# A change to a kernel

A Trainium2 kernel in Tile. Each change is traced through the code before it is run; then its result is given, and at the end why.

## The inputs

From the reference program:

~~~python
D_MODEL = 1024
BATCH = 1
SEQ = 1024
DEPTH = 2
GRID_W = 64
NA_HEAD_DIM = 64
NA_WIDTH = D_MODEL // 2
NA_HEADS = NA_WIDTH // NA_HEAD_DIM
NA_WIN_R = 8
NA_WIN_C = 16
HY_WIDTH = D_MODEL // 2
HY_SHORT = 3
HY_EMB = 33
HY_FFN = 64
HY_TARGET = 1e-2
HY_FAST_PCT = 0.3
HY_SLOW_PCT = 1.5
SG_WIDTH = D_MODEL // 2
SG_GROUPS = 8
SG_CHUNK = 128
CV_WIDTH = D_MODEL // 2
CV_KERNEL = 31
MLP_HIDDEN = 4 * D_MODEL
N_EVEN = (DEPTH + 1) // 2
N_ODD = DEPTH // 2
EPS = 1e-6
kernel_name = 'hybrid_natten_hyena_gmlp_conformer_encoder'
_first_inputs = setup_inputs
_narrow_inputs = setup_inputs
~~~

The reference program's inputs, by name, type and shape:

~~~text
x: float32 [1, 1024, 1024]
norm_g: float32 [2, 2, 1024]
ev_w_in: float32 [1, 1024, 3072]
ev_rpb: float32 [1, 8, 15, 31]
hy_conv_w: float32 [1, 3, 1536]
hy_conv_b: float32 [1, 1536]
hy_w1: float32 [1, 33, 64]
hy_b1: float32 [1, 64]
hy_w2: float32 [1, 64, 64]
hy_b2: float32 [1, 64]
hy_w3: float32 [1, 64, 64]
hy_b3: float32 [1, 64]
hy_freq: float32 [1, 64]
hy_w_out: float32 [1, 64, 1024]
hy_skip: float32 [1, 512]
ev_w_out: float32 [1, 1024, 1024]
od_w_in: float32 [1, 1024, 2048]
sg_ln_g: float32 [1, 512]
sg_ln_b: float32 [1, 512]
sg_w: float32 [1, 8, 128, 128]
sg_b: float32 [1, 8, 128]
cv_dw_w: float32 [1, 31, 512]
cv_dw_b: float32 [1, 512]
cv_ln_g: float32 [1, 512]
cv_ln_b: float32 [1, 512]
od_w_out: float32 [1, 1024, 1024]
mlp_w1: float32 [2, 1024, 4096]
mlp_w2: float32 [2, 4096, 1024]
final_g: float32 [1024]
~~~

## The kernel

This version passes the check below. Parts that the changes do not touch are left out, as marked.

~~~python
import math
from itertools import chain
from contextlib import ExitStack
import numpy as np
import concourse.bass as bass
import concourse.tile as tile
from concourse import mybir
F32 = mybir.dt.float32
F32R = mybir.dt.float32r
AF = mybir.ActivationFunctionType
ALU = mybir.AluOpType
AX = mybir.AxisListType
PSUM = bass.MemoryType.PSUM
P = 128
D = 1024
T = 1024
HB = 512
EPS = 1e-6
MASKED = -1e30
SIDE_TAPS = (12, 12, 12, 15)
LEAD = 11
CONV_SPAN = 175
NORM_LEAD = 2
SGU_SIDE = (1, 4)
RING = 2
TAP_SPAN = (34.0, 38.0, 38.0, 38.0)
MULT_ENG = lambda nc: nc.vector
GATE_ENG = lambda nc: nc.vector
V_NG = 0
V_FG = 32
V_CW = 40
V_CB = 76
V_SKIP = 88
V_DW = 92
V_DB = 216
V_CG = 220
V_CLB = 224
V_SB = 228
V_FB = 236
NV = 240
class Builder:
    def __init__(self, ctx, tc, A, out):
        self.tc, self.nc, self.A, self.out = tc, tc.nc, A, out
        nc = self.nc
        pool = lambda name, bufs, **k: ctx.enter_context(tc.tile_pool(name=name, bufs=bufs, **k))
        self.const = pool("const", 1)
        self.sm = pool("sm", 4)
        self.wr = pool("wr", 2)
        self.wp = pool("wp", 2)
        self.pp = pool("parts", 16)
        self.ar = pool("ar", 15)
        self.ps = pool("ps", 8, space=PSUM)
        self.dr = pool("dr", 1, space=bass.MemoryType.DRAM)
        self.vec = self.const.tile([P, NV], F32, name="vec")
        nc.sync.dma_start(out=self.vec, in_=A["vec"])
        self.ident = self.const.tile([P, P], F32, name="ident")
        nc.sync.dma_start(out=self.ident, in_=A["ident"])
        self.ones = self.const.tile([P, P], F32, name="ones")
        nc.vector.memset(self.ones, 1.0)
        self.zeros = self.const.tile([P, P], F32, name="zeros")
        nc.vector.memset(self.zeros, 0.0)
        self.panels = []
        self.pending = None
        self.tails, self.early = [], []
        self.wp2 = None
        self.limit, self.split_eng = 1 << 30, nc.gpsimd
        self.x0d = [self.dr.tile([P, 1024], F32, name=f"x0d{c}") for c in range(4)]
        self.w2d = [self.dr.tile([P, 1024], F32, name=f"w2d{c}") for c in range(4)]
        self.attd = [self.dr.tile([P, 1024], F32, name=f"attd{c}") for c in range(4)]
        self.ud = self.dr.tile([4, P, 2, HB], F32, name="ud")
        self.bd = [[self.dr.tile([P, 1024], F32, name=f"bd{k}{q}") for q in range(4)] for k in range(2)]
        self.hspec = [[self.dr.tile([P, 1024], F32, name=f"hs{k}{q}") for q in range(4)] for k in range(2)]
        self.raw, self.split, self.used = {}, {}, 0
        self.extra = -1
    def tx(self, dt=F32):
        return self.xp.tile([P, 1024], dt, name="tx", tag="tx")
    def tp(self):
        return self.pp.tile([P, 1024], F32R, name="tp", tag="tp")
    def t4(self, dt=F32):
        return self.ar.tile([P, 1024], dt, name="t4", tag="t4")
    def t2(self, dt=F32):
        return self.k2.tile([P, HB], dt, name="t2", tag="t2")
    def bank(self):
        return self.ps.tile([P, HB], F32, name="bank", tag="bank")
    def v(self, col, p=slice(0, P)):
        return self.vec[p, col:col + 1]
    def hi_lo(self, src, hi, lo, eng=None):
        self.nc.scalar.copy(out=hi, in_=src)
        (eng or self.nc.vector).tensor_tensor(out=lo, in0=src, in1=hi.bitcast(F32), op=ALU.subtract)
    def split4(self, src, tile=None):
        tile = tile or (lambda: self.t4(F32R))
        hi, lo = tile(), tile()
        self.hi_lo(src, hi, lo)
        return hi, lo
    def load_parts(self, src, raw, tile):
        t = raw()
        self.nc.sync.dma_start(out=t, in_=src)
        return self.split4(t, tile)
    def _load(self, i):
        if i < min(len(self.panels), self.limit) and i not in self.raw:
            r = self.wr.tile([P, 1024], F32, name="wraw", tag="wraw")
            self.nc.sync.dma_start(out=r, in_=self.panels[i])
            self.raw[i] = r
    def _split(self, i):
        if i < min(len(self.panels), self.limit) and i not in self.split:
            self._load(i)
            if i == self.extra:
                hi, lo = self.tp(), self.tp()
            else:
                pool = self.wp2 if self.wp2 is not None and i % 3 == 2 else self.wp
                hi = pool.tile([P, 1024], F32R, name="whi", tag="whi")
                lo = pool.tile([P, 1024], F32R, name="wlo", tag="wlo")
            self.hi_lo(self.raw.pop(i), hi, lo, self.split_eng)
            self.raw[i] = None
            self.split[i] = (hi, lo)
    def panel(self, ahead=1):
        i = self.used
        self.used += 1
        for k in range(i, i + 1 + ahead):
            self._split(k)
        self._load(i + 1 + ahead)
        return self.split.pop(i) if i in self.split else None
    def mm3(self, out, lhs, rhs, start, stop):
        (lh, ll), (rh, rl) = lhs, rhs
        mm = self.nc.tensor.matmul
        mm(out=out, lhsT=lh, rhs=rh, start=start, stop=False)
        mm(out=out, lhsT=lh, rhs=rl, start=False, stop=False)
        mm(out=out, lhsT=ll, rhs=rh, start=False, stop=stop)
    def inv_sqrt(self, var, n):
        nc = self.nc
        s = self.sm.tile([P, 8], F32, name="is_s", tag="is_s")
        r = self.sm.tile([P, 8], F32, name="is_r", tag="is_r")
        t = self.sm.tile([P, 8], F32, name="is_t", tag="is_t")
# ... lines 134 to 139 left out
        o = self.sm.tile([P, 8], F32, name="is_o", tag="is_o")
        nc.vector.tensor_tensor(out=o[:, :n], in0=r[:, :n], in1=t[:, :n], op=ALU.mult)
        return o
    def token_sums(self, acc, b=None, start=True, stop=True, n=8):
        b = self.bank() if b is None else b
        for j in range(n):
            self.nc.tensor.matmul(out=b[:, j:j + 1], lhsT=acc[:, j * P:(j + 1) * P], rhs=self.ones[:, 0:1],
                                  start=start and j == 0, stop=stop and j == n - 1)
        return b
    def spread_half(self, c):
        b = self.bank()
        for j in range(c.shape[1]):
            self.nc.tensor.matmul(out=b[:, j * P:(j + 1) * P], lhsT=c[:, j:j + 1].broadcast_to([P, P]),
                                  rhs=self.ident, start=True, stop=True)
        return b
    def spread(self, c, o=None):
        o = self.t4() if o is None else o
        for h in range(2):
            self.nc.scalar.copy(out=o[:, h * HB:(h + 1) * HB], in_=self.spread_half(c[:, 4 * h:4 * h + 4]))
        return o
    def rstd(self, acc, n, got):
        b = self.token_sums(acc)
        var = self.sm.tile([P, 8], F32, name="var", tag="var")
        self.nc.vector.tensor_scalar(out=var, in0=b[:, 0:8], scalar1=1.0 / n, scalar2=EPS,
                                     op0=ALU.mult, op1=ALU.add)
        got.append(self.inv_sqrt(var, 8))
        yield
        got.append(self.spread(got[0]))
        yield
    def first_panels(self, xg, acc):
        got = []
        steps = self.rstd(acc, D, got)
        def parts():
            yield xg[:2]
            next(steps)
            yield xg[:5]
            next(steps)
            yield xg
        self.two_panels(parts())
        return got
    def add_square(self, acc, x, first):
        nc = self.nc
        if first:
            nc.scalar.activation(out=acc, in_=x, func=AF.Square)
        else:
            s = self.t4()
            nc.scalar.activation(out=s, in_=x, func=AF.Square)
            nc.vector.tensor_tensor(out=acc, in0=acc, in1=s, op=ALU.add)
    def scaled_parts(self, x, gcol):
        hi, lo = self.tp(), self.tp()
        self.nc.scalar.activation(out=hi, in_=x, func=AF.Identity, scale=self.v(gcol))
        self.nc.vector.scalar_tensor_tensor(out=lo, in0=x, scalar=self.v(gcol), in1=hi.bitcast(F32),
                                            op0=ALU.mult, op1=ALU.subtract)
        return hi, lo
    def scaled_input(self):
        nc = self.nc
        xg, acc = [], self.t4()
# ... lines 197 to 207 left out
        var = self.sm.tile([P, 8], F32, name="var", tag="var")
        nc.vector.tensor_scalar(out=var, in0=b[:, 0:8], scalar1=1.0 / D, scalar2=EPS, op0=ALU.mult, op1=ALU.add)
        self.rb = self.rbp.tile([P, 1024], F32, name="rb")
# ... lines 211 to 252 left out
        res = []
# ... lines 254 to 266 left out
    def dft(self, terms, kc, evac):
        b = self.bank()
        n = 2 * len(terms)
        i = 0
        for pan, cs, x in terms:
            for rc in range(2):
                s = slice(cs * HB + rc * 256 + kc * P, cs * HB + rc * 256 + (kc + 1) * P)
                self.mm3(b, (pan[0][:, s], pan[1][:, s]),
                         (x[0][:, rc * HB:(rc + 1) * HB], x[1][:, rc * HB:(rc + 1) * HB]),
                         i == 0, i == n - 1)
                i += 1
        evac(b)
    def filters(self, st):
# ... lines 280 to 282 left out
        first = [True]
        def squares(h):
            s = self.t4()
            nc.scalar.activation(out=s, in_=h, func=AF.Square)
            if first[0]:
                nc.gpsimd.tensor_tensor(out=ss, in0=s[:, :HB], in1=s[:, HB:], op=ALU.add)
                first[0] = False
            else:
                for i in range(2):
                    nc.gpsimd.tensor_tensor(out=ss, in0=ss, in1=s[:, i * HB:(i + 1) * HB], op=ALU.add)
        re, im = slice(0, HB), slice(HB, 1024)
        b = {}
        for q in (0, 2, 1, 3):
# ... lines 296 to 306 left out
            for kc in range(2):
# ... lines 308 to 319 left out
                else:
                    def onto(x, op, flip=False):
                        return lambda k: nc.vector.tensor_tensor(out=x, in0=k if flip else x, in1=x if flip else k, op=op)
                    self.dft([(pan, 0, gp)], kc, onto(b[1, kc][:, re], ALU.add))
# ... lines 324 to 333 left out
        var = self.sm.tile([P, 8], F32, name="var", tag="var")
        nc.vector.tensor_copy(out=var[:, :4], in_=k[:, :4])
        sc = self.inv_sqrt(var[:, :4], 4)
        self.fscale = self.const.tile([P, 4], F32, name="fscale")
        nc.vector.tensor_copy(out=self.fscale, in_=sc[:, :4])
    def filter_spectrum(self):
        for kc in range(2):
            b = []
            for q in range(4):
                t = self.tx()
                self.nc.sync.dma_start(out=t, in_=self.bd[kc][q])
                b.append(t)
            for k, t in enumerate(self.butterfly(b, [self.nc.gpsimd, self.nc.vector], -1, self.tx())):
                self.nc.sync.dma_start(out=self.hspec[kc][k], in_=t)
                yield 1.0
    def butterfly(self, x, eng, sign, n):
        e = lambda i: eng[i % len(eng)]
        e(0).tensor_tensor(out=n, in0=x[0], in1=x[2], op=ALU.subtract)
        e(1).tensor_tensor(out=x[0], in0=x[0], in1=x[2], op=ALU.add)
        e(0).tensor_tensor(out=x[2], in0=x[1], in1=x[3], op=ALU.subtract)
        e(1).tensor_tensor(out=x[1], in0=x[1], in1=x[3], op=ALU.add)
        return self.second_half([x[0], x[1]], [n, x[2]], x[3], eng, sign)
    def second_half(self, s, d, n, eng, sign):
        e = lambda i: eng[i % len(eng)]
        re, im = slice(0, HB), slice(HB, 1024)
        e(0).tensor_tensor(out=n, in0=s[0], in1=s[1], op=ALU.add)
        e(1).tensor_tensor(out=s[0], in0=s[0], in1=s[1], op=ALU.subtract)
        m, p = s[1], d[0]
        e(0).tensor_tensor(out=m[:, re], in0=d[0][:, re], in1=d[1][:, im], op=ALU.add)
        e(1).tensor_tensor(out=m[:, im], in0=d[0][:, im], in1=d[1][:, re], op=ALU.subtract)
        e(0).tensor_tensor(out=p[:, re], in0=d[0][:, re], in1=d[1][:, im], op=ALU.subtract)
        e(1).tensor_tensor(out=p[:, im], in0=d[0][:, im], in1=d[1][:, re], op=ALU.add)
        return [n, m, s[0], p] if sign < 0 else [n, p, s[0], m]
    def project(self, pan, act, evac, chunks=range(8)):
        for _ in self.project_steps(pan, act, evac, chunks):
            pass
    def project_steps(self, pan, act, evac, chunks=range(8)):
        chunks = list(chunks)
        bs = [self.bank(), self.bank()]
        for n, c in enumerate(chunks):
            for h in range(2):
                hs = slice(h * HB, (h + 1) * HB)
                s = slice(n * P, (n + 1) * P)
                self.mm3(bs[h], (pan[0][:, s], pan[1][:, s]), (act[c][0][:, hs], act[c][1][:, hs]),
                         n == 0, n == len(chunks) - 1)
            if n == 4:
                while self.tails:
                    self.tails.pop(0)()
            yield 1.3
        for h in range(2):
            evac(bs[h], slice(h * HB, (h + 1) * HB))
    def two_panels(self, xg_steps, each=None):
        pans = [self.panel(1), self.panel(0)]
        banks = [[self.bank(), self.bank()] for _ in pans]
        c = 0
        for n, xg in enumerate(xg_steps):
# ... lines 390 to 399 left out
    def first_products(self):
        hid, got = self.filter_hidden(), {}
        def steps():
            for xg in self.scaled_input():
                got["xg"] = xg
                yield xg
        def each(n):
            if n in (1, 3, 5, 7):
                got["st"] = next(hid)
        self.two_panels(steps(), each)
        return got["xg"], got["st"]
    def panel_product(self, xg, evac):
        if self.early:
            for h, b in enumerate(self.early.pop(0)):
                evac(b, slice(h * HB, (h + 1) * HB))
        else:
            yield from self.project_steps(self.panel(), xg, evac)
    def hyena_in(self, c, xg):
        nc, rb = self.nc, self.rb
        ys = {}
        for part in (1, 2, 0):
            p = self.t4()
            def evac(b, hs):
                nc.vector.tensor_tensor(out=p[:, hs], in0=b, in1=rb[:, hs], op=ALU.mult)
            yield from self.panel_product(xg, evac)
            y = self.t4()
            k = 4 * part + c
            w = [self.v(V_CW + 12 * j + k) for j in range(3)]
            nc.vector.tensor_scalar(out=y, in0=p, scalar1=w[1], scalar2=self.v(V_CB + k),
                                    op0=ALU.mult, op1=ALU.add)
            nc.vector.scalar_tensor_tensor(out=y[:, 1:], in0=p[:, :T - 1], scalar=w[0], in1=y[:, 1:],
                                           op0=ALU.mult, op1=ALU.add)
            nc.vector.scalar_tensor_tensor(out=y[:, :T - 1], in0=p[:, 1:], scalar=w[2], in1=y[:, :T - 1],
                                           op0=ALU.mult, op1=ALU.add)
            ys[part] = y
            if part == 2:
                u = ys[1]
                nc.gpsimd.tensor_tensor(out=u, in0=ys[2], in1=ys[1], op=ALU.mult)
        def tail():
            uv = u.rearrange("p (r q) -> p q r", q=4)
            for rc in range(2):
                b = self.bank()
                for q in range(4):
                    nc.tensor.transpose(out=b[:, q * P:(q + 1) * P],
                                        in_=uv[:, q, rc * P:(rc + 1) * P], identity=self.ident)
                t = self.t2()
                nc.scalar.copy(out=t, in_=b)
                nc.sync.dma_start(
                    out=self.ud[:, :, rc, c * P:(c + 1) * P].rearrange("q r c -> r q c"),
                    in_=t.rearrange("r (q c) -> r q c", q=4))
            nc.sync.dma_start(out=self.x0d[c], in_=ys[0])
            w2 = self.t4()
            nc.vector.scalar_tensor_tensor(out=w2, in0=u, scalar=self.v(V_SKIP + c), in1=ys[0],
                                           op0=ALU.mult, op1=ALU.mult)
            nc.sync.dma_start(out=self.w2d[c], in_=w2)
        self.tails.append(tail)
    def qkv(self, i, xg, res):
        nc, rb = self.nc, self.rb
        q, k, v = self.t4(), self.t4(), self.t4()
        yield from self.project_steps(self.panel(), xg, lambda b, hs: nc.vector.scalar_tensor_tensor(
            out=q[:, hs], in0=b, scalar=0.125, in1=rb[:, hs], op0=ALU.mult, op1=ALU.mult))
        yield from self.project_steps(self.panel(), xg, lambda b, hs: nc.vector.tensor_tensor(
            out=k[:, hs], in0=b, in1=rb[:, hs], op=ALU.mult))
        qk = [self.queries_keys(hb, q, k) for hb in range(2)]
        yield from self.project_steps(self.panel(), xg, lambda b, hs: nc.vector.tensor_tensor(
            out=v[:, hs], in0=b, in1=rb[:, hs], op=ALU.mult))
        yield 0.5
        vs = self.values(v)
        res[i] = [(qk[hb], vs[hb]) for hb in range(2)]
        yield 0.5
    def queries_keys(self, hb, q, k):
        nc = self.nc
        a, z = slice(64 * hb, 64 * hb + 64), slice(64 - 64 * hb, 128 - 64 * hb)
        sq, kh, kl = self.t4(F32R), self.t4(F32R), self.t4(F32R)
        nc.scalar.copy(out=sq[a], in_=q[a])
        nc.vector.tensor_tensor(out=sq[z], in0=q[a], in1=sq.bitcast(F32)[a], op=ALU.subtract)
        nc.scalar.copy(out=kh[a], in_=k[a])
        nc.gpsimd.tensor_tensor(out=kl[a], in0=k[a], in1=kh.bitcast(F32)[a], op=ALU.subtract)
        nc.sync.dma_start(out=kh.bitcast(F32)[z], in_=kh.bitcast(F32)[a])
        nc.sync.dma_start(out=kl.bitcast(F32)[z], in_=kl.bitcast(F32)[a])
        return sq, kh, kl
    def values(self, v):
        nc = self.nc
        vs = [self.t4(F32R), self.t4(F32R)]
        for g in range(2):
            b = self.bank()
            for j in range(4):
                nc.tensor.transpose(out=b[:, j * P:(j + 1) * P], in_=v[:, (4 * g + j) * P:(4 * g + j + 1) * P],
# ... lines 488 to 496 left out
    def softmax(self, R, qk, edge, inner):
# ... lines 498 to 504 left out
        e = self.epool.tile([P, 640], F32, name="e", tag="e")
        m = None
        for lo, hi in pieces:
            b = self.bank()
            for i, kk in enumerate((kh, kl)):
                nc.tensor.matmul(out=b[:, :hi - lo], lhsT=sq[:, R * P:(R + 1) * P],
                                 rhs=kk[:, j0 * P + lo:j0 * P + hi], start=(i == 0), stop=(i == 1))
            m2 = self.sm.tile([P, 1], F32, name="mx", tag="mx")
            nc.vector.tensor_tensor_reduce(
                out=e[:, lo:hi], in0=b[:, :hi - lo], in1=tab[:, off + lo:off + hi],
                scale=-1.0, scalar=(3e38 if m is None else m), op0=ALU.add, op1=ALU.min, accum_out=m2)
            m = m2
        sm = self.sm.tile([P, 1], F32, name="sum", tag="sum")
        nc.scalar.activation(out=e[:, :n], in_=e[:, :n], func=AF.Exp, bias=m, scale=-1.0, accum_out=sm)
        ri = self.sm.tile([P, 1], F32, name="ri", tag="ri")
# ... lines 520 to 525 left out
    def heads(self, i, forms, last):
        nc = self.nc
        o = self.t4()
        for hb in range(2):
            hd = 2 * i + hb
            qk, vs = forms[i][hb]
            edge = self.bpool.tile([P, 896], F32, name="edge", tag="edge")
            inner = self.bpool.tile([P, 640], F32, name="inner", tag="inner")
            nc.sync.dma_start(out=edge, in_=self.A["bias"][hd][:, :896])
            nc.sync.dma_start(out=inner, in_=self.A["bias"][hd][:, 896:1536])
            for u in range(4):
                probs = []
                for R in (2 * u, 2 * u + 1):
                    probs.append(self.softmax(R, qk, edge, inner))
                    yield 0.5
                if self.pending is not None:
                    yield from self.values_product(*self.pending)
                self.pending = (i, hb, u, probs, vs, o)
        if last:
            yield from self.values_product(*self.pending)
            self.pending = None
    def values_product(self, i, hb, u, probs, vs, o):
        nc = self.nc
        half, rp = u // 2, u % 2
        a = slice(64 * hb, 64 * hb + 64)
        if rp == 0:
            self.ob = self.bank()
        ob = self.ob
        first, last = min(j0 for _, j0, _ in probs), max(j0 + n for _, j0, n in probs)
        pts = []
        for jp in range(first, last, 2):
            b = self.bank()
            for jj in range(2):
                for r, (e, j0, n) in enumerate(probs):
                    j = jp + jj - j0
                    nc.tensor.transpose(out=b[:, (2 * jj + r) * P:(2 * jj + r + 1) * P],
                                        in_=e[:, j * P:(j + 1) * P] if 0 <= j < n else self.zeros,
                                        identity=self.ident)
            pt = self.t2(F32R), self.t2(F32R)
            self.hi_lo(b, pt[0], pt[1])
            pts.append(pt)
            yield 0.45
        yield 0.1
        for j in range(first, last):
            for k in range(2):
                p = pts[(j - first) // 2][k]
                nc.tensor.matmul(out=ob[:, rp * 256:(rp + 1) * 256], lhsT=vs[:, j * P:(j + 1) * P],
                                 rhs=p[:, ((j - first) % 2) * 256:((j - first) % 2 + 1) * 256],
                                 start=(j == first and k == 0), stop=(j == last - 1 and k == 1))
        yield 1.0
        if rp == 1:
            t = self.t2()
            nc.scalar.copy(out=t[0:64], in_=ob[64:128])
            nc.vector.tensor_tensor(out=o[a, half * HB:(half + 1) * HB], in0=ob[0:64], in1=t[0:64], op=ALU.add)
            if hb == 1 and half == 1:
                nc.sync.dma_start(out=self.attd[i], in_=o)
    def conv_forward(self, res):
        nc = self.nc
        re, im = slice(0, HB), slice(HB, 1024)
        us = [self.load_parts(self.ud[q].rearrange("r k c -> r (k c)"), self.t4, self.tp) for q in range(4)]
        for q in range(4):
            u = us[q]
            pan = self.panel()
            for kc in range(2):
                if q < 2:
                    res[kc][1][q] = self.t4()
                else:
                    res[kc][0][q - 2] = self.t4()
                for cs, sl in ((0, re), (1, im)):
                    def evac(b):
                        d = res[kc][1][q % 2][:, sl]
                        if q < 2:
                            nc.scalar.copy(out=d, in_=b)
                        else:
                            nc.vector.tensor_tensor(out=res[kc][0][q - 2][:, sl], in0=b, in1=d, op=ALU.add)
                            nc.vector.tensor_tensor(out=d, in0=d, in1=b, op=ALU.subtract)
                    self.dft([(pan, cs, u)], kc, evac)
                    yield 1.3
    def conv_spectrum(self, res, z):
        nc = self.nc
        ve, po = nc.vector, nc.gpsimd
        re, im = slice(0, HB), slice(HB, 1024)
        for kc in range(2):
            sp = self.second_half(res[kc][0], res[kc][1], self.t4(), [ve, po], -1)
            yield 6.0
            for k in range(4):
                h = self.t4()
                nc.sync.dma_start(out=h, in_=self.hspec[kc][k])
                x = sp[k]
                m1, m2 = self.t4(), self.t4()
                x3 = x.rearrange("p (c n) -> p c n", c=2)
                hb = lambda sl: h[:, sl].rearrange("p (o n) -> p o n", o=1).broadcast_to([P, 2, HB])
                ve.tensor_tensor(out=m1.rearrange("p (c n) -> p c n", c=2), in0=x3, in1=hb(re), op=ALU.mult)
                po.tensor_tensor(out=m2.rearrange("p (c n) -> p c n", c=2), in0=x3, in1=hb(im), op=ALU.mult)
                ve.tensor_tensor(out=x[:, re], in0=m1[:, re], in1=m2[:, im], op=ALU.subtract)
                ve.tensor_tensor(out=x[:, im], in0=m1[:, im], in1=m2[:, re], op=ALU.add)
                yield 3.0
            zz = self.butterfly(sp, [ve, po], +1, self.t4())
            yield 8.0
            z.append([self.split4(t, self.tp) for t in zz])
            yield 4.0
    def conv_inverse(self, z):
        nc = self.nc
        ve, po = nc.vector, nc.gpsimd
        hy = [self.t4() for _ in range(4)]
        x0, w2 = [], []
        for c in range(4):
            t, w = self.t4(), self.t4()
            nc.sync.dma_start(out=t, in_=self.x0d[c])
            nc.sync.dma_start(out=w, in_=self.w2d[c])
            x0.append(t.rearrange("p (r q) -> p q r", q=4))
            w2.append(w.rearrange("p (r q) -> p q r", q=4))
        for q in range(4):
            pan = self.panel()
            for cp in range(2):
                b = self.bank()
                for c in (2 * cp, 2 * cp + 1):
                    ob = b[:, (c % 2) * 256:(c % 2 + 1) * 256]
                    n = 0
                    for kc in range(2):
                        for cs in range(2):
                            l = slice(cs * HB + c * P, cs * HB + (c + 1) * P)
                            r = slice(cs * HB + kc * 256, cs * HB + (kc + 1) * 256)
                            zt = z[kc][q]
                            self.mm3(ob, (zt[0][:, l], zt[1][:, l]), (pan[0][:, r], pan[1][:, r]), n == 0, n == 3)
                            n += 1
                    t = self.t2()
                    ve.scalar_tensor_tensor(out=t[:, :256], in0=ob, scalar=self.fscale[:, c:c + 1],
                                            in1=x0[c][:, q, :], op0=ALU.mult, op1=ALU.mult)
                    po.tensor_tensor(out=hy[c].rearrange("p (r q) -> p q r", q=4)[:, q, :], in0=t[:, :256],
                                     in1=w2[c][:, q, :], op=ALU.add)
        return hy
    def take_residual(self, f, x, xs, acc, gcol, parts, store=None):
        xs.append(x)
        if store is not None:
            self.nc.sync.dma_start(out=store[f], in_=x)
        self.add_square(acc, x, f == 0)
        if gcol is not None:
            parts.append(self.scaled_parts(x, gcol + f))
    def out_half(self, act, xs, source, last=None):
        for pq in range(4):
            pan = self.panel()
            for ff in range(2):
                f = 2 * pq + ff
                if source is not None:
                    x = self.tx()
                    self.nc.sync.dma_start(out=x, in_=source(f))
                    xs.append(x)
                x = xs[f]
                yield from self.project_steps(
                    (pan[0][:, ff * HB:], pan[1][:, ff * HB:]), act,
                    lambda b, hs: self.nc.vector.tensor_tensor(out=x[:, hs], in0=b, in1=x[:, hs], op=ALU.add),
                    range(4))
                if last is not None:
                    last(f, x)
    def attended(self):
        res = []
        for t in self.attd:
            x = self.t4()
            self.nc.sync.dma_start(out=x, in_=t)
            res.append(self.split4(x, self.tp))
        return res
    def mlp(self, xs, xg, acc, gcol, keep):
        nc = self.nc
        _, rb = self.first_panels(xg, acc)
        h = {}
        def s1(c):
            t = self.t4(F32R), self.t4(F32R)
            h[c] = t
            def evac(b, hs):
                r = self.t2()
                nc.vector.scalar_tensor_tensor(out=r, in0=b, scalar=0.0, in1=rb[:, hs], op0=ALU.max, op1=ALU.mult)
                nc.scalar.activation(out=r, in_=r, func=AF.Square)
                self.hi_lo(r, t[0][:, hs], t[1][:, hs])
            run(self.panel_product(xg, evac))
        nb = 8
        acc2 = self.t4()
        parts, done = [], []
        store = None
        if keep is not None:
            store = [self.dr.tile([P, 1024], F32, name=f"xd{keep}{f}") for f in range(8)]
        def s2(b):
            for dq in range(4):
                pan = self.panel()
                for dd in range(2):
                    f = 2 * dq + dd
                    bs = [self.bank(), self.bank()]
                    for n in range(4):
                        for hh in range(2):
                            hs = slice(hh * HB, (hh + 1) * HB)
                            s = slice(n * 256 + dd * P, n * 256 + (dd + 1) * P)
                            self.mm3(bs[hh], (pan[0][:, s], pan[1][:, s]),
                                     (h[4 * b + n][0][:, hs], h[4 * b + n][1][:, hs]), n == 0, n == 3)
                    for hh in range(2):
                        hs = slice(hh * HB, (hh + 1) * HB)
                        nc.vector.tensor_tensor(out=xs[f][:, hs], in0=bs[hh], in1=xs[f][:, hs], op=ALU.add)
                    if b == nb - 1:
                        self.take_residual(f, xs[f], done, acc2, gcol, parts, store)
            for n in range(4):
                del h[4 * b + n]
        for kind, i in mlp_order():
            if kind == 2 and i == nb - 1 and gcol is None:
                return self.finish(xs, h)
            (s1 if kind == 1 else s2)(i)
        return done, parts, acc2, store
    def odd_mixer(self, xg, acc, store):
        rc, rb = self.first_panels(xg, acc)
        gated, conv, sums, xs, res = [], [], [], [], {}
        def products():
            self.split_eng = GATE_ENG(self.nc)
            for c in range(4):
                yield from self.gate(c, xg, rb, gated)
            u = [None] * 4
            vp = [(self.tx(F32R), self.tx(F32R)) for _ in range(4)]
            ln = self.tx()
            self.nc.sync.dma_start(out=ln.rearrange("p (k c) -> p k c", k=2), in_=self.A["lnrow"])
            self.split_eng = self.nc.vector
            yield from self.units(xg, rc, u, vp, ln)
            self.split_eng = self.nc.vector
            yield from self.sgu(u, vp, res)
        def convolution():
            nc = self.nc
            ring = [self.t4() for _ in range(RING)]
            for c in range(4):
                yield from self.depthwise(gated, c, conv, ring)
                if c == 1:
                    total = self.t4()
                    nc.gpsimd.tensor_tensor(out=total, in0=conv[0], in1=conv[1], op=ALU.add)
                elif c == 2:
                    nc.gpsimd.tensor_tensor(out=total, in0=total, in1=conv[c], op=ALU.add)
            sums.append(total)
        weave(products(), 133, convolution(), CONV_SPAN, lead=LEAD)
        weave(self.out_half(res["c"], xs, lambda f: store[f]), 1, self.conv_norm(conv, sums[0], res), 1, NORM_LEAD)
        parts, done, acc2 = [], [], self.t4()
        run(self.out_half(res["a"], xs, None, lambda f, x: self.take_residual(f, x, done, acc2, V_NG + 24, parts)))
        return done, parts, acc2
    def gate(self, c, xg, rb, gated):
        nc = self.nc
        w = [self.t2(), self.t2()]
        def sig(b, hs):
            t = w[hs.start // HB]
            nc.vector.tensor_tensor(out=t, in0=b, in1=rb[:, hs], op=ALU.mult)
            nc.scalar.activation(out=t, in_=t, func=AF.Sigmoid)
            MULT_ENG(nc).tensor_tensor(out=t, in0=t, in1=rb[:, hs], op=ALU.mult)
        yield from self.panel_product(xg, sig)
        a = self.t4()
        yield from self.panel_product(xg, lambda b, hs: nc.vector.tensor_tensor(
            out=a[:, hs], in0=b, in1=w[hs.start // HB], op=ALU.mult))
        gated.append(a)
    def units(self, xg, rc, u, vp, ln):
        v = []
        mv = self.sm.tile([P, 16], F32, name="mv", tag="mv")
        norm = self.sgu_norm(v, mv, ln, vp)
        for which in (1, 0):
            bs = [self.bank() for _ in range(8)]
            for pc in range(4):
                pan = self.panel()
                for t in range(8):
                    for cc in range(2):
                        c = 2 * pc + cc
                        s = slice(cc * HB, (cc + 1) * HB)
                        ts = slice(t * P, (t + 1) * P)
                        self.mm3(bs[t], (xg[c][0][:, ts], xg[c][1][:, ts]), (pan[0][:, s], pan[1][:, s]),
                                 c == 0, c == 7)
                    if pc == 3:
                        if which == 1:
# ... lines 792 to 795 left out
                            st = self.sm.tile([P, 6], F32, name="bn", tag="bn")
# ... lines 797 to 811 left out
        def span(j):
            s = j - 15
            o0, o1 = max(0, -s), T - max(0, s)
            return slice(o0, o1), slice(o0 + s, o1 + s)
# ... lines 816 to 843 left out
    def sgu_norm(self, v, mv, ln, vp):
        nc = self.nc
        mean, var = (mv.rearrange("p (t k) -> p k t", k=2)[:, k, :] for k in range(2))
        ve = self.sm.tile([P, 8], F32, name="var", tag="var")
# ... lines 848 to 864 left out
        pan = self.panel()
# ... lines 866 to 884 left out
        res = []
# ... lines 886 to 899 left out
    def conv_norm(self, conv, total, out):
# ... lines 901 to 917 left out
        var = self.sm.tile([P, 8], F32, name="var", tag="var")
# ... lines 919 to 922 left out
        yield 1.0
        res = []
        for c in range(4):
            nc.vector.tensor_tensor(out=conv[c], in0=conv[c], in1=rb, op=ALU.mult)
            nc.scalar.activation(out=conv[c], in_=conv[c], func=AF.Silu, scale=self.v(V_CG + c),
                                 bias=self.v(V_CLB + c))
            res.append(self.split4(conv[c], self.tp))
            yield 2.0
        out["a"] = res
    def finish(self, xs, h):
        nc = self.nc
        pans = [self.panel() for _ in range(4)]
        def scale(hs, w, acc, last):
            n = w // P
            b = self.token_sums(acc, stop=False, n=n)
            for k, q in enumerate(last):
                self.token_sums(q, b, start=False, stop=k == len(last) - 1, n=n)
            var = self.sm.tile([P, 8], F32, name="var", tag="var")
            nc.vector.tensor_scalar(out=var[:, :n], in0=b[:, :n], scalar1=1.0 / D, scalar2=EPS,
# ... lines 942 to 948 left out
            for f in range(8):
                x = xs[f][:, hs]
                if f % 4 == 3:
                    nc.scalar.activation(out=x, in_=x, func=AF.Copy, scale=self.v(V_FG + f))
                    nc.gpsimd.tensor_tensor(out=x, in0=x, in1=rs[:, :w], op=ALU.mult)
                else:
                    nc.vector.scalar_tensor_tensor(out=x, in0=x, scalar=self.v(V_FG + f), in1=rs[:, :w],
                                                   op0=ALU.mult, op1=ALU.mult)
                nc.sync.dma_start(out=self.out[:, f, hs], in_=x)
                yield
        steps = iter(())
        for lo, w in ((0, 512), (512, 512)):
            hs = slice(lo, lo + w)
            acc, last = self.t4(), []
            for f in range(8):
                pan, dd = pans[f // 2], f % 2
                b = self.bank()
                for n in range(4):
                    s = slice(n * 256 + dd * P, n * 256 + (dd + 1) * P)
                    self.mm3(b[:, :w], (pan[0][:, s], pan[1][:, s]), (h[28 + n][0][:, hs], h[28 + n][1][:, hs]), n == 0, n == 3)
                x = xs[f][:, hs]
                nc.vector.tensor_tensor(out=x, in0=b[:, :w], in1=x, op=ALU.add)
                q = acc if f == 0 else self.t4()
                nc.scalar.activation(out=q[:, :w], in_=x, func=AF.Square)
                if f > 5:
                    last.append(q)
                elif f:
                    nc.vector.tensor_tensor(out=acc[:, :w], in0=acc[:, :w], in1=q[:, :w], op=ALU.add)
                for _ in range((0, 1, 0, 0, 1, 2, 3, 3)[f]):
                    next(steps, None)
            steps = scale(hs, w, acc, last)
        run(steps)
    def build(self):
        A, nc = self.A, self.nc
        pn = self.panels
        hyena = lambda c: [A["w_in0"][12 + 4 * part + c] for part in (1, 2, 0)]
        heads = lambda i: [A["w_in0"][4 * part + i] for part in range(3)]
        pn += hyena(0) + hyena(1) + heads(0) + hyena(2) + heads(1) + heads(2) + hyena(3) + heads(3)
        for q in range(4):
            pn.append(A["dftf"][q])
        for pq in range(4):
            pn.append(A["w_out0"][0, pq])
        for q in range(4):
            pn.append(A["dfti"][q])
        for pq in range(4):
            pn.append(A["w_out0"][1, pq])
        self.mlp_panels(0)
        for c in range(4):
            pn.append(A["w_in1"][12 + c])
            pn.append(A["w_in1"][8 + c])
        for which in (1, 0):
            for pc in range(4):
                pn.append(A["w_in1t"][which, pc])
        pn.append(A["sgw"])
        for half in range(2):
            for pq in range(4):
                pn.append(A["w_out1"][half, pq])
        self.mlp_panels(1)
        forms, tc = {}, self.tc
        with tc.tile_pool(name="rbp", bufs=1) as self.rbp, tc.tile_pool(name="k2", bufs=13) as self.k2:
            with tc.tile_pool(name="xa", bufs=5) as self.xp:
                xg, st = self.first_products()
                run(self.hyena_in(0, xg))
                weave(self.hyena_in(1, xg), 32, self.filters(st), 40)
                weave(self.qkv(0, xg, forms), 32, self.filter_spectrum(), 10)
            with tc.tile_pool(name="ep", bufs=4) as self.epool, tc.tile_pool(name="bp", bufs=2) as self.bpool:
                weave(self.heads(0, forms, False), 24, chain(self.hyena_in(2, xg), self.qkv(1, xg, forms)), 64, -6)
                weave(self.heads(1, forms, False), 24, chain(self.qkv(2, xg, forms), self.hyena_in(3, xg)), 64)
                weave(self.heads(2, forms, False), 24, self.qkv(3, xg, forms), 32)
                while self.tails:
                    self.tails.pop(0)()
                res = [([None, None], [None, None]) for _ in range(2)]
                weave(self.heads(3, forms, True), 24, self.conv_forward(res), 22)
        with tc.tile_pool(name="k2", bufs=4) as self.k2, tc.tile_pool(name="xb", bufs=9) as self.xp, \
                tc.tile_pool(name="wp2", bufs=1) as self.wp2:
            z, xs = [], []
            self.split_eng = nc.vector
            weave(self.conv_spectrum(res, z), 60, self.out_half(self.attended(), xs, lambda f: A["xT"][:, f, :]), 41)
            hy = [self.split4(t, self.tp) for t in self.conv_inverse(z)]
            parts, done, acc = [], [], self.t4()
            run(self.out_half(hy, xs, None, lambda f, x: self.take_residual(f, x, done, acc, V_NG + 8, parts)))
            xs, parts, acc, store = self.mlp(xs, parts, acc, V_NG + 16, 0)
            xs, parts, acc = self.odd_mixer(parts, acc, store)
            self.extra = len(pn) - 1
            self.mlp(xs, parts, acc, None, None)
    def mlp_panels(self, l):
        for kind, i in mlp_order():
            if kind == 1:
                self.panels.append(self.A["w1"][l, i])
            else:
                for dq in range(4):
                    self.panels.append(self.A["w2"][l, i, dq])
def run(steps):
    for _ in steps:
        pass
def weave(a, na, b, nb, lead=0.0):
    done, left = [-lead, 0.0], [a, b]
    while left[0] is not None or left[1] is not None:
        k = 0 if left[1] is None or (left[0] is not None and done[0] / na <= done[1] / nb) else 1
        try:
            done[k] += next(left[k])
        except StopIteration:
            left[k] = None
def mlp_order():
    o = [(1, c) for c in range(6)]
    for b in range(8):
        o.append((2, b))
        if b < 7:
            o += [(1, 4 * b + c) for c in (6, 7, 8, 9) if 4 * b + c < 32]
    return o
def panels_fm(w):
    k, n = w.shape
    return np.ascontiguousarray(w.reshape(k // P, P, n // P, P).transpose(2, 1, 0, 3)).reshape(n // P, P, k)
def cols(v):
    v = np.asarray(v)
    return v.reshape(-1, P).T
def layouts(i):
    A = {}
    g = {k: np.asarray(v) for k, v in i.items()}
    f32 = np.float32
    A["xT"] = np.ascontiguousarray(g["x"][0].T.reshape(8, P, T).transpose(1, 0, 2))
    vec = np.zeros((P, NV), f32)
    vec[:, V_NG:V_NG + 32] = cols(g["norm_g"])
# ... lines 1072 to 1093 left out
    w = g["mlp_w2"].reshape(2, 8, 4, P, 4, 256)
    A["w2"] = np.ascontiguousarray(w.transpose(0, 1, 4, 3, 2, 5)).reshape(2, 8, 4, P, 1024)
    A["sgw"] = np.ascontiguousarray(g["sg_w"][0].transpose(2, 0, 1)).reshape(P, 1024)
    A["lnrow"] = np.ascontiguousarray(np.stack([np.broadcast_to(g[n][0][None], (P, HB))
# ... lines 1098 to 1121 left out
    for q in range(4):
        n = ((2 * k[None, :] + 1) * (4 * r[:, None] + q)) % 4096
        a = math.pi * n / 2048.0
        for cs, m in enumerate((np.cos(a), -np.sin(a))):
            fw[q, :, cs] = m.reshape(2, P, 256).transpose(1, 0, 2)
            iv[q, :, cs] = m.T.reshape(2, P, 256).transpose(1, 0, 2) / 1024.0
    A["dftf"] = fw.reshape(4, P, 1024)
    A["dfti"] = iv.reshape(4, P, 1024)
# ... lines 1130 to 1132 left out
    kc = np.arange(64)[None, None, None, :]
    cs = np.clip(qc - 8, 0, 48)
    ok = (kc >= cs) & (kc < cs + 16)
    tabs = []
    for d, inner in ((np.arange(-6, 8), False), (np.arange(-4, 6), True)):
        d = d[None, None, :, None]
        m = ok & (((d - a >= -4) & (d - a <= 3)) if inner else (d == d))
# ... lines 1140 to 1145 left out
def kernel(**inputs):
    import concourse.bacc as _bacc
    import concourse.tile as _tile
    from concourse.bass_utils import run_bass_kernel_spmd as _run
    nc = _bacc.Bacc("TRN2", target_bir_lowering=False, num_devices=1)
    arrays, A = {}, {}
    for name, a in layouts(inputs).items():
        arrays[f"in_{name}_dram"] = a
        A[name] = nc.dram_tensor(f"in_{name}_dram", a.shape, mybir.dt.from_np(a.dtype), kind="ExternalInput").ap()
    out = nc.dram_tensor("out_0_dram", (P, 8, T), F32, kind="ExternalOutput").ap()
# ... lines 1156 to 1162 left out
~~~

## The check

Each version is built for the chip and then run in the instruction-level simulator with its race detector on. The run must end, and the outputs must be finite and agree with the reference within bounds. A version can fail by a data race, a semaphore race, a deadlock, NaN or inf, wrong values, a read of memory that it has not written, or a refusal by the build. The simulator fills memory that was never written with NaN and refuses most reads of bytes that still belong to an earlier tile. Tile gives a tile its slot at its first write; tiles of one tag take their slots in the order in which the code first writes them, while other ready work may be reordered; a deadlock over slots is found when the kernel is built. The race detector takes semaphore waits and drains, with what follows from them, as order. Queue order serves between TensorE's matmuls and transposes, except in the row-tile case below; on another engine it does not order a compute instruction's write after an earlier compute instruction's read, whatever the distance. It also counts as data races, when nothing orders them, two engines on one PSUM bank and 32-partition quadrant, reads included; two matmuls from different row tiles of one tiling mode into one bank and quadrant; and two Pool instructions in which different Q7 cores both read or both write the same 16 partitions, the cores being counted from each operand's start partition. A wait on an engine's compute instruction covers its earlier compute instructions. Most reads of SBUF or PSUM bytes last written under another tensor's name are refused, padding included.

## Change 1, to the kernel above

~~~diff
--- before.py
+++ after.py
@@ -21,6 +21,7 @@
 LEAD = 11
 CONV_SPAN = 175
 NORM_LEAD = 2
+HEADS_SPAN = 50
 SGU_SIDE = (1, 4)
 RING = 2
 TAP_SPAN = (34.0, 38.0, 38.0, 38.0)
@@ -74,8 +75,8 @@
         self.extra = -1
     def tx(self, dt=F32):
         return self.xp.tile([P, 1024], dt, name="tx", tag="tx")
-    def tp(self):
-        return self.pp.tile([P, 1024], F32R, name="tp", tag="tp")
+    def tp(self, dt=F32R):
+        return self.pp.tile([P, 1024], dt, name="tp", tag="tp")
     def t4(self, dt=F32):
         return self.ar.tile([P, 1024], dt, name="t4", tag="t4")
     def t2(self, dt=F32):
@@ -582,15 +583,18 @@
     def conv_forward(self, res):
         nc = self.nc
         re, im = slice(0, HB), slice(HB, 1024)
-        us = [self.load_parts(self.ud[q].rearrange("r k c -> r (k c)"), self.t4, self.tp) for q in range(4)]
+        load = lambda q: self.load_parts(self.ud[q].rearrange("r k c -> r (k c)"), lambda: self.tp(F32), self.tp)
+        us = [load(0), load(1)]
         for q in range(4):
             u = us[q]
             pan = self.panel()
+            if q < 2:
+                us.append(load(q + 2))
             for kc in range(2):
                 if q < 2:
-                    res[kc][1][q] = self.t4()
+                    res[kc][1][q] = self.tp(F32)
                 else:
-                    res[kc][0][q - 2] = self.t4()
+                    res[kc][0][q - 2] = self.tp(F32)
                 for cs, sl in ((0, re), (1, im)):
                     def evac(b):
                         d = res[kc][1][q % 2][:, sl]
@@ -1014,16 +1018,15 @@
             with tc.tile_pool(name="ep", bufs=4) as self.epool, tc.tile_pool(name="bp", bufs=2) as self.bpool:
                 weave(self.heads(0, forms, False), 24, chain(self.hyena_in(2, xg), self.qkv(1, xg, forms)), 64, -6)
                 weave(self.heads(1, forms, False), 24, chain(self.qkv(2, xg, forms), self.hyena_in(3, xg)), 64)
-                weave(self.heads(2, forms, False), 24, self.qkv(3, xg, forms), 32)
-                while self.tails:
-                    self.tails.pop(0)()
-                res = [([None, None], [None, None]) for _ in range(2)]
-                weave(self.heads(3, forms, True), 24, self.conv_forward(res), 22)
+                res, z = [([None, None], [None, None]) for _ in range(2)], []
+                weave(self.heads(2, forms, False), 24, chain(self.qkv(3, xg, forms), self.conv_forward(res)), 54)
+                spectrum = self.conv_spectrum(res, z)
+                weave(self.heads(3, forms, True), HEADS_SPAN, spectrum, 60, whole=False)
         with tc.tile_pool(name="k2", bufs=4) as self.k2, tc.tile_pool(name="xb", bufs=9) as self.xp, \
                 tc.tile_pool(name="wp2", bufs=1) as self.wp2:
-            z, xs = [], []
+            xs = []
             self.split_eng = nc.vector
-            weave(self.conv_spectrum(res, z), 60, self.out_half(self.attended(), xs, lambda f: A["xT"][:, f, :]), 41)
+            weave(spectrum, 60, self.out_half(self.attended(), xs, lambda f: A["xT"][:, f, :]), 41)
             hy = [self.split4(t, self.tp) for t in self.conv_inverse(z)]
             parts, done, acc = [], [], self.t4()
             run(self.out_half(hy, xs, None, lambda f, x: self.take_residual(f, x, done, acc, V_NG + 8, parts)))
@@ -1041,9 +1044,9 @@
 def run(steps):
     for _ in steps:
         pass
-def weave(a, na, b, nb, lead=0.0):
+def weave(a, na, b, nb, lead=0.0, whole=True):
     done, left = [-lead, 0.0], [a, b]
-    while left[0] is not None or left[1] is not None:
+    while left[0] is not None or (whole and left[1] is not None):
         k = 0 if left[1] is None or (left[0] is not None and done[0] / na <= done[1] / nb) else 1
         try:
             done[k] += next(left[k])
~~~

### Trace

1. The hunks, in order.
 - `HEADS_SPAN = 50`: a weave weight only.
 - `tp(self, dt=F32R)`: tag "tp" of pool "parts" (16 bufs, [P, 1024] of 4 bytes) may now hold F32 tiles.
 - `conv_forward`: the raw loads of `ud` and the eight `res` tiles move from `t4` (15 bufs) to `tp(F32)`. Loads 2 and 3 are issued inside trips q=0 and q=1.
 - `build`: `conv_forward` is chained behind `qkv(3)`. The explicit drain of `self.tails` goes. `spectrum` starts beside `heads(3)` with `whole=False` and continues beside `out_half(self.attended(), ...)`.
 - `weave`: with `whole=False` it stops when generator `a` is exhausted.

2. Does `ud` still have all its writers once the `while self.tails` block is gone? `hyena_in(3)` appends its tail at the end of the heads(1) weave. `qkv(3)` calls `project_steps`, which at `n == 4` runs `self.tails.pop(0)()`. That is in its first projection, before `conv_forward` begins. The tail writes `self.ud[:, :, rc, c*P...]` for c=3, and `load(q)` is created later on the same DRAM tile, so the tracked dependency remains. Closed by the `n == 4` branch.

3. Panel order: after heads(3)'s three panels come four `dftf`, four `w_out0[0]`, then four `dfti`. `heads` and `conv_spectrum` take no panel. The calls are `qkv(3)`, `conv_forward`, `out_half(attended)`, `conv_inverse`, which is the same order. This one closes.

4. Types: the raw tile and the `res` tiles are F32 under a tag of F32R tiles of equal bytes, and tag "t4" already mixes the two. The raw tile is written by a DMA before `hi_lo` reads it. `res[kc][1][q]` is fully written by two ACT copies (cs 0 into `re`, cs 1 into `im`) at q<2. `res[kc][0][q-2]` is written from PSUM bank `b` and `d`, one PSUM input. No operand is illegal.

5. Slots of "tp" in `conv_forward`. `xg` holds 16 until the last product of `qkv(3)`. `load(0)` then needs slots that those matmuls free, and they do not depend on the load.
 - q=0: u0, u1, u2 take 6, `res` takes 2, and raws are transient: 8 plus raws.
 - q=1: u1, u2, u3 take 6, `res` 4: 10 (u0 is finished).
 - q=2: u2, u3 take 4, `res` 6: 10.
 - q=3: u3 takes 2, `res` 8: 10.
 All are under 16. On leaving, 8 slots hold `res`: four for kc=0 and four for kc=1.

6. Slots of "tp" in `conv_spectrum`, kc=0. `second_half(res[0][0], res[0][1], self.t4(), ..., -1)` returns `[n, m, s[0], p]`, with n a t4, `m = s[1]`, `p = d[0]`. So sp = [t4, S1, S0, D0], where S0, S1, D0 are `res` tiles in "tp", and D1 is dead afterwards.
 `butterfly(sp, ..., +1, self.t4())` calls `second_half([x0, x1], [n, x2], x3)`. It returns `[n, p, s[0], m]` = [x3, new t4, x0, x1] = [D0, t4, t4, S1]. S0 is dead after it.
 `z.append([self.split4(t, self.tp) for t in zz])` takes 8 slots. Live: kc=1's four, D0, S1 and 8 new, at most 14. kc=0 fits.

7. The same for kc=1. Nothing frees z[0] before `conv_inverse`, which reads `z[kc][q]` for both kc. So 8 slots stay taken. kc=1's own D0 and S1 are live when its split starts. Even with every other "tp" tile gone, 6 are free:
 - zz[0] = D0: hi, lo leave 4 free; D0 dies, 5 free.
 - zz[1], a t4: 3 free.
 - zz[2], a t4: 1 free.
 - zz[3] = S1: hi takes the last. lo is written by `tensor_tensor(out=lo, in0=src, in1=hi...)` with src = S1, so S1 is still live at lo's first write.
 The count at that write is 8 (z[0]) + 8 (z[1]) + 1 (S1) = 17 against 16 bufs. Does any other instruction release one of those 17? z tiles are released by `conv_inverse`, whose matmuls of trip q need only `z[0][q]` and `z[1][q]`; S1 is released only by the instruction that waits. None does if z[1] is written before the attended tiles; if it is written after them, trip q=0 can release `z[0][0]` and `z[1][0]`.

8. Does this count contradict the passing version? There the `res` tiles are t4, so the peak of z alone is 16 and the 8 attended tiles are freed by `out_half` matmuls that need nothing from z. It fits exactly with none to spare. The move of `res` to "tp" is what adds the seventeenth.

9. Where does `attended()` fall in the order? It is evaluated as an argument of the second weave and writes 8 tp tiles. In heads(3) each `values_product` yields at most 4×0.45+1.1 = 2.9 and nine of them run, with 16 softmax yields of 0.5: at most 34.1. The z[1] split needs `done[1]` = 56, so a share of 56/60 = 0.933, against 34.1/50 = 0.68. So z[1] is always written after the attended tiles.
 With windows of 2, 3, 3, 2 transposes the total is about 27.8, so spectrum passes 30: z[0] is split and kc=1's `second_half` has been issued. Then attended needs 8 beside z[0]'s 8, while D0 and S1 of kc=1 remain: 18 against 16. The seventh attended tile waits for D0 or S1. Those are released only by the z[1] split, whose tp tiles come later in the tag's order. This is a cycle, met before step 7's shortage.

10. Can reordering by the scheduler help? Other ready work may move, but first writes within tag "tp" keep code order. In step 9 no order of other work frees a slot, since the excess is among tiles needed at once.

11. Remaining places. "t4" in conv_spectrum: n, h, m1, m2 and the butterfly's extra tile, beside `o` and heads(3)'s forms (two halves of sq, kh, kl, vs hi and lo: 10). That is about 11 + up to 5 within one k, at or past 15, but m1, m2 and h are freed by vector work of their own trip, so it only waits. `self.split_eng` is still gpsimd for the dftf panels, both inputs in SBUF. `spectrum` keeps using `self.tp` and `self.t4`, whose pools outlive the inner `with`; it uses neither `k2` nor `epool`. No earlier failure appears.

12. Weighing. No data race, unwritten read or illegal operand was found. Two slot shortages on tag "tp" were found; the one in step 7 is a cycle only if z[1] is written before the attended tiles, and the one in step 9 is a cycle for the present weave weights. The forecast is that building the kernel reports a deadlock over the slots of "parts".

Verdict before the run: it deadlocks (chance of passing: 3 in 100).

### Result

The version deadlocked.

~~~text
DeadlockException: Deadlock detected!
Tile whi_4940 (needed by I-4942, InstTensorCopy from kernel.py::89) is waiting for a slot of tag 'whi' (without tag= or offset=, a tile's tag is its name) of pool 'wp' (bufs=2); all of that tag's slots are held by whi_3986, whi_4858.
Tile wraw_5010 (needed by I-5011, InstDMACopy from kernel.py::103) is waiting for a slot of tag 'wraw' (without tag= or offset=, a tile's tag is its name) of pool 'wr' (bufs=2); all of that tag's slots are held by wraw_4862, wraw_4944.
Tile whi_5006 (needed by I-5008, InstTensorCopy from kernel.py::89) is waiting for a slot of tag 'whi' (without tag= or offset=, a tile's tag is its name) of pool 'wp2' (bufs=1); all of that tag's slots are held by whi_4757.
Tile bank_4948 (needed by I-4950, InstMatmult from kernel.py::127) is waiting for a slot of tag 'bank' (without tag= or offset=, a tile's tag is its name) of pool 'ps' (bufs=8); all of that tag's slots are held by bank_4765, bank_4766, bank_4811, bank_4812, bank_4866, bank_4867, bank_4912, bank_4913.
Tile tp_4745 (needed by I-4747, InstTensorCopy from kernel.py::89) is waiting for a slot of tag 'tp' (without tag= or offset=, a tile's tag is its name) of pool 'parts' (bufs=16); all of that tag's slots are held by tp_3758, tp_4037, tp_4594, tp_4595, tp_4598, tp_4599, tp_4602, tp_4603, tp_4606, tp_4607, tp_4727, tp_4728, tp_4733, tp_4734, tp_4739, tp_4740.
If the tiles on a line above must be live at the same time, raise bufs= for their tag or give some of them another tag.
  line 1159, in kernel: with _tile.TileContext(nc, schedule_with_timeline_sim=True) as tc:
~~~

## Trying a fix

Step 9 found it: `tp_4745` is the seventh attended tile; z[0] holds `tp_4594` to `tp_4607`, attended `tp_4727` to `tp_4740`, and kc=1's D0 and S1 `tp_3758`, `tp_4037`. Both belong in `t4`, leaving 8 + 8.

~~~diff
--- before.py
+++ after.py
@@ -593,7 +593,7 @@
             for kc in range(2):
                 if q < 2:
-                    res[kc][1][q] = self.tp(F32)
+                    res[kc][1][q] = self.t4() if (kc, q) == (1, 0) else self.tp(F32)
                 else:
-                    res[kc][0][q - 2] = self.tp(F32)
+                    res[kc][0][q - 2] = self.t4() if (kc, q) == (1, 3) else self.tp(F32)
                 for cs, sl in ((0, re), (1, im)):
                     def evac(b):
~~~

S0 and D1 of kc=1 stay in `tp` but die without needing another `tp` slot, so z[0] and attended fill exactly 16 and z[1] follows `out_half`. The risk is `t4`: eight tiles of heads(3)'s forms, D0, S1, n, h, m1, m2 make 14, and `o` makes 15 of 15. heads(2)'s leftovers free themselves. A hidden second fault remains possible, but a pass is likely. Chance of passing: 80 in 100.

The patched version passed the check.

The pass confirms that a legal slot order exists with D0 and S1 of kc=1 in `t4`. It does not confirm the forecast's peak of 15 in that tag, and the patched version was not run on a chip. The patch cures the fault and adds no explicit ordering. It gives up two of the eight `res` tiles' move to `tp`, and the early spectrum stays. The two lines were tested only together, and no other printed place needs mending.

## Why change 1 failed

The deciding rule is the check's: tiles of one tag are first written in code order, so a z[1] tile may not overtake an attended tile that waits. Before the change the `res` tiles were in `t4`. The attended tiles and z[0] filled `tp` exactly, and `out_half`, which takes no `tp` tile, released the attended ones for z[1].

On a chip. The build stops while the instructions are being ordered, so no program exists and nothing reaches a chip.

The trace in hindsight. Step 9 decided it: "The seventh attended tile waits for D0 or S1" is the reported wait. Step 7's count, 17 against 16 at zz[3]'s lo, recounts correctly but was never reached, because the build stopped earlier. In the patched version S1 is a t4, so z[0] and z[1] need 16 there. One count is false. Step 11 says "vs hi and lo: 10", but `values` makes two tiles, `vs = [self.t4(F32R), self.t4(F32R)]`, one per `hb`. The forms are 6 + 2 = 8 tiles, so with `o` 9, not "about 11". That count matters for the repair, which puts two more tiles into `t4`. Step 9's figure of 27.8 assumed window sizes that are left out, though its bound of 34.1 does not.

To carry over. When working tiles move into a tag that already fills its pool with long-lived results, count slots at each first write in code order, with the source still live until its last read. Check whether the releasing instruction needs a later tile of that same tag.
